# A change to a kernel

A Trainium2 kernel in Tile. Each change is traced through the code before it is run; then its result is given, and at the end why.

## The inputs

From the reference program:

~~~python
D_MODEL = 1024
BATCH = 1
SEQ = 512
DEPTH = 1
DEC_BATCH = 8
DEC_SEQ = 16
PAST_LEN = 512
CHUNK = 64
Q_BLOCK = 128
N_HEADS = D_MODEL // 128
QK_NOPE = 64
QK_ROPE = 32
V_DIM = 64
KV_LORA = D_MODEL // 4
Q_LORA = 3 * KV_LORA
CONV_CH = D_MODEL // 2
CONV_W = 31
D_FF = 4 * D_MODEL
PLE_DIM = 256
ROPE_THETA = 10000.0
RMS_EPS = 1e-6
LN_EPS = 1e-5
SM_SCALE = (QK_NOPE + QK_ROPE) ** -0.5
NEG_INF = -1e30
OFF_KV = Q_LORA
OFF_KR = OFF_KV + KV_LORA
OFF_CONV = OFF_KR + QK_ROPE
OFF_GATE = OFF_CONV + 2 * CONV_CH
IN_W = OFF_GATE + 2 * D_MODEL
kernel_name = 'mla_conformer_parallel_stream_encoder_step'
_drawn_inputs = setup_inputs
def setup_inputs(seed: int = 0) -> dict:
    key = jax.random.key(seed)
    ks = jax.random.split(key, 32)
    f32 = jnp.float32
    L = DEPTH
    def nrm(k, shape, scale):
        return jax.random.normal(k, shape, f32) * scale
    def gain(k, n):
        return 1.0 + 0.1 * jax.random.normal(k, (L, n), f32)
    return {
        'x_prompt': nrm(ks[0], (BATCH, SEQ, D_MODEL), 1.0),
        'x_sample': nrm(ks[1], (DEC_BATCH, DEC_SEQ, D_MODEL), 1.0),
        'p_prompt': nrm(ks[2], (L, BATCH, SEQ, PLE_DIM), 1.0),
        'p_sample': nrm(ks[3], (L, DEC_BATCH, DEC_SEQ, PLE_DIM), 1.0),
        'cache_kv_latent': nrm(ks[4], (L, DEC_BATCH, PAST_LEN, KV_LORA), 1.0),
        'cache_k_rope': nrm(ks[5], (L, DEC_BATCH, PAST_LEN, QK_ROPE), 1.0),
        'cache_conv': nrm(ks[6], (L, DEC_BATCH, CONV_W - 1, CONV_CH), 0.5),
        'norm_mix_g': gain(ks[7], D_MODEL),
        'w_in': nrm(ks[8], (L, D_MODEL, IN_W), D_MODEL ** -0.5),
        'q_norm_g': gain(ks[9], Q_LORA),
        'w_uq': nrm(ks[10], (L, Q_LORA, N_HEADS, QK_NOPE + QK_ROPE), Q_LORA ** -0.5),
        'kv_norm_g': gain(ks[11], KV_LORA),
        'w_uk': nrm(ks[12], (L, KV_LORA, N_HEADS, QK_NOPE), KV_LORA ** -0.5),
        'w_uv': nrm(ks[13], (L, KV_LORA, N_HEADS, V_DIM), KV_LORA ** -0.5),
        'w_attn_out': nrm(ks[14], (L, N_HEADS * V_DIM, D_MODEL), (N_HEADS * V_DIM) ** -0.5),
        'conv_w': nrm(ks[15], (L, CONV_W, CONV_CH), CONV_W ** -0.5),
        'conv_b': nrm(ks[16], (L, CONV_CH), 0.01),
        'conv_ln_g': gain(ks[17], CONV_CH),
        'conv_ln_b': nrm(ks[18], (L, CONV_CH), 0.01),
        'w_conv_out': nrm(ks[19], (L, CONV_CH, D_MODEL), CONV_CH ** -0.5),
        'w_out': nrm(ks[20], (L, D_MODEL, D_MODEL), D_MODEL ** -0.5),
        'norm_ffn_g': gain(ks[21], D_MODEL),
        'w_ff_up': nrm(ks[22], (L, D_MODEL, D_FF), D_MODEL ** -0.5),
        'w_ff_down': nrm(ks[23], (L, D_FF, D_MODEL), D_FF ** -0.5),
        'ple_norm_g': gain(ks[24], D_MODEL),
        'w_ple_gate': nrm(ks[25], (L, D_MODEL, D_MODEL), D_MODEL ** -0.5),
        'w_ple_proj': nrm(ks[26], (L, PLE_DIM, D_MODEL), PLE_DIM ** -0.5),
        'final_norm_g': 1.0 + 0.1 * jax.random.normal(ks[27], (D_MODEL,), f32),
    }
def setup_inputs(seed=0):
    import zlib
    import numpy as np
    out = dict(_drawn_inputs(seed))
    spreads = {}
    factors = {'cache_k_rope': 2.779,
     'q_norm_g': 8.0,
     'conv_b': 8.0,
     'conv_ln_b': 8.0,
     'ple_norm_g': 4.638}
    for name, (base, spread) in spreads.items():
        noise = np.random.default_rng([zlib.crc32(name.encode()), seed]).standard_normal(out[name].shape)
        drawn = base * np.exp(spread * noise) if base else spread * noise
        out[name] = __import__('jax').numpy.asarray(drawn.astype(out[name].dtype))
    for name, factor in factors.items():
        out[name] = (out[name] * factor).astype(out[name].dtype)
    return out
~~~

## The kernel

This version passes the check below. Parts that the changes do not touch are left out, as marked.

~~~python
from contextlib import ExitStack
import concourse.bass as bass
import concourse.tile as tile
from concourse import mybir
from concourse.masks import make_identity
from concourse._compat import with_exitstack
F32 = mybir.dt.float32
F32R = mybir.dt.float32r
AF = mybir.ActivationFunctionType
ALU = mybir.AluOpType
AX = mybir.AxisListType
P = 128
D = 1024
NP_ = 512
NB = 8
NQ = 16
NS = NB * NQ
T = NP_ + NS
HT = T // 2
NT = T // P
H = 8
DN = 64
DR = 32
HALF = DR // 2
C = 256
QL = 768
CC = 512
W = 31
HIST = W - 1
FF = 4096
PLE = 256
EPS = 1e-6
LN_EPS = 1e-5
SM_SCALE = 96 ** -0.5
NEG = -1e30
G_MIX, G_Q, G_KV, G_FFN, G_PLE, G_FIN = 0, 8, 14, 16, 24, 32
LN_G, LN_B, CB, CW = 40, 44, 48, 52
NCOLS = CW + 4 * W
class Slots:
    def __init__(self, pool, prefix, n, cols):
        self.pool, self.prefix, self.cols = pool, prefix, cols
        self.free_ = [f"{prefix}{i}" for i in range(n)]
        self.tag = {}
    def get(self, shape, name, dt=F32):
        tag = self.free_.pop(0)
        t = self.pool.tile(shape, dt, tag=tag, name=name)
        self.tag[id(t)] = (tag, t)
        return t
    def free(self, *ts):
        for t in ts:
            self.free_.append(self.tag.pop(id(t))[0])
@with_exitstack
def encoder_step_kernel(ctx: ExitStack, tc: tile.TileContext, a: dict, o: dict):
    nc = tc.nc
    cpool = ctx.enter_context(tc.tile_pool(name="cpool", bufs=1))
    qpool = ctx.enter_context(tc.tile_pool(name="qpool", bufs=1))
    wraw = ctx.enter_context(tc.tile_pool(name="wraw", bufs=3))
# ... lines 58 to 65 stand in the diff
        return tpool.tile(shape, dt, tag="t", name=name)
# ... lines 67 to 73 stand in the diff
        return ap.rearrange("p (s n) -> p s n", s=2)
    vec = cpool.tile([P, NCOLS], F32, name="vec")
    nc.scalar.dma_start(vec, a["vec"])
    ident = cpool.tile([P, P], F32, name="ident")
    make_identity(nc, ident)
    ones = cpool.tile([P, P], F32, name="ones")
    nc.gpsimd.memset(ones, 1.0)
    pw = cpool.tile([P, 2], F32, name="pw")
    nc.gpsimd.memset(pw[:, 0:1], -0.5)
    nc.gpsimd.memset(pw[:, 1:2], -1.0)
    def col(base, i):
        return vec[:, base + i : base + i + 1]
    jobs = []
# ... lines 87 to 110 left out
    ready = []
    pos = [0]
    def prep():
        if pos[0] >= len(jobs):
            return
        src, cols, nm = jobs[pos[0]]
        pos[0] += 1
        raw = wraw.tile([P, 1024], F32, tag="raw", name=f"raw_{nm}")
        nc.sync.dma_start(raw[:, :cols], src)
        hi = wspl.tile([P, 1024], F32R, tag="hi", name=f"hi_{nm}")
        nc.scalar.activation(hi[:, :cols], raw[:, :cols], AF.Identity)
# ... lines 122 to 137 stand in the diff
    def split(hi, lo, src, g=None):
        if g is None:
            nc.scalar.activation(hi, src, AF.Identity)
            nc.vector.tensor_tensor(out=lo, in0=src, in1=hi.bitcast(F32), op=ALU.subtract)
        else:
            nc.scalar.activation(hi, src, AF.Identity, scale=g)
            nc.vector.scalar_tensor_tensor(
                out=lo, in0=src, scalar=g, in1=hi.bitcast(F32), op0=ALU.mult, op1=ALU.subtract
            )
    def colsum(src, name):
        ps = mm_ps(name)
        for s in range(2):
            nc.tensor.matmul(ps[:, s, :HT], ones, src[:, s * HT : (s + 1) * HT], start=True, stop=True)
        return ps
    def tok_sum(src, name):
        ps = s_ps(name)
        for t in range(NT):
            nc.tensor.matmul(ps[:, t : t + 1], src[:, t * P : (t + 1) * P], ones[:, 0:1], start=True, stop=True)
        return ps[:, :NT]
    def small(name):
# ... lines 158 to 166 stand in the diff
    def spread(out, r, name):
        dg = tmp([P, T], f"dg_{name}")
        nc.vector.tensor_tensor(
            out=dg.rearrange("p (t n) -> p t n", t=NT),
            in0=ident[:, None, :].to_broadcast([P, NT, P]),
            in1=r[:, :, None].to_broadcast([P, NT, P]),
            op=ALU.mult,
        )
        ps = colsum(dg, f"psb_{name}")
        nc.scalar.activation(v2(out), halves(ps), AF.Copy)
    def sqsum(acc, src, first, name):
        if first:
            nc.scalar.activation(acc, src, AF.Square)
        else:
            sq = tmp([P, T], name)
            nc.scalar.activation(sq, src, AF.Square)
            nc.gpsimd.tensor_tensor(out=acc, in0=acc, in1=sq, op=ALU.add)
    def sqsum_ps(acc, ps, first, name):
        if first:
            nc.scalar.activation(v2(acc), halves(ps), AF.Square)
        else:
            sq = tmp([P, T], name)
            nc.scalar.activation(v2(sq), halves(ps), AF.Square)
            nc.gpsimd.tensor_tensor(out=acc, in0=acc, in1=sq, op=ALU.add)
    def big(name):
        t = [[Q.get([P, 4, T], f"{name}{p}{i}", F32R) for i in range(2)] for p in "hl"]
        return t, [(t[0][k // 4][:, k % 4, :], t[1][k // 4][:, k % 4, :]) for k in range(8)]
# ... lines 194 to 226 stand in the diff
        nc.gpsimd.tensor_tensor(out=uP[:, ct, HIST:], in0=ga[:, :NP_], in1=gb[:, :NP_], op=ALU.mult)
        nc.gpsimd.tensor_tensor(
            out=uS[:, ct, :, HIST:],
            in0=ga[:, NP_:].rearrange("p (b q) -> p b q", b=NB),
# ... lines 231 to 236 stand in the diff
        for ct in range(4):
            for j in range(W):
                wj = col(CW, ct * W + j)
                for dst, src in (
                    (acc[:, ct, :NP_], uP[:, ct, j : j + NP_]),
                    (
                        acc[:, ct, NP_:].rearrange("p (b q) -> p b q", b=NB),
                        uS[:, ct, :, j : j + NQ],
                    ),
                ):
                    if j == 0:
                        nc.vector.tensor_scalar(
                            out=dst, in0=src, scalar1=wj, scalar2=col(CB, ct), op0=ALU.mult, op1=ALU.add
                        )
                    else:
                        nc.vector.scalar_tensor_tensor(
                            out=dst, in0=src, scalar=wj, in1=dst, op0=ALU.mult, op1=ALU.add
                        )
                yield
    conv = conv_ops()
    def taps(n):
# ... lines 258 to 301 stand in the diff
        o2 = tmp([P, T], f"o2_{name}")
        t1 = tmp([P, T], f"t1_{name}")
        t2 = tmp([P, T], f"t2_{name}")
        nc.gpsimd.tensor_tensor(out=o1[:n], in0=xa, in1=cs, op=ALU.mult)
        nc.vector.tensor_tensor(out=t1[:n], in0=xb, in1=sn, op=ALU.mult)
        nc.vector.tensor_tensor(out=o1[:n], in0=o1[:n], in1=t1[:n], op=ALU.subtract)
        nc.gpsimd.tensor_tensor(out=o2[:n], in0=xb, in1=cs, op=ALU.mult)
        nc.vector.tensor_tensor(out=t2[:n], in0=xa, in1=sn, op=ALU.mult)
        nc.vector.tensor_tensor(out=o2[:n], in0=o2[:n], in1=t2[:n], op=ALU.add)
        return o1, o2
    o1, o2 = rope_pair(kra[:HALF], krb[:HALF], HALF, "k")
# ... lines 313 to 346 stand in the diff
            nc.scalar.dma_start(
                qT[h // 4][64 + i * HALF : 64 + (i + 1) * HALF, h % 4, :], ot[h * HALF : (h + 1) * HALF]
            )
    for m in range(4):
        ps = mm_ps(f"qn{m}")
        gemm(ps, blocks(slab(), range(6)), cq)
        for j in range(2):
            h = 2 * m + j
            nc.vector.tensor_tensor(
                out=v2(qT[h // 4][:DN, h % 4, :]),
                in0=ps[j * DN : (j + 1) * DN, :, :HT],
                in1=v2(cbc[j * DN : (j + 1) * DN]),
                op=ALU.mult,
            )
        taps(4)
# ... lines 362 to 370 stand in the diff
            nc.vector.tensor_tensor(out=v2(g_), in0=halves(ps), in1=v2(r1), op=ALU.mult)
            nc.scalar.activation(ap[m], g_, AF.Sigmoid)
            taps(6)
        return t, ap
    sc_t, sc = gate("sc")
# ... lines 376 to 405 stand in the diff
    sw = [(swT[0][:, k, :], swT[1][:, k, :]) for k in range(4)]
    for j in range(4):
        sl = slab()
        for i in range(2):
            m = 2 * j + i
            ps = mm_ps(f"co{m}")
            gemm(ps, blocks(sl, range(4 * i, 4 * i + 4)), sw)
            nc.vector.tensor_tensor(out=v2(sc[m]), in0=halves(ps), in1=v2(sc[m]), op=ALU.mult)
    Q.free(*swT)
    wuk = Q.get([DN, H, C], "wukT")
    nc.sync.dma_start(wuk, a["w_ukT"])
    qlat = Q.get([P, 2, NB, H, NQ], "qlat")
    for ct in range(2):
        for g in range(2):
            ps = s_ps(f"qlat{ct}{g}")
            for i in range(4):
                h = 4 * g + i
                nc.tensor.matmul(
                    ps[:, i * NS : (i + 1) * NS],
                    wuk[:, h, ct * P : (ct + 1) * P],
                    qT[g][:DN, i, NP_:],
# ... lines 427 to 435 left out
    wq = Q.get([P, 2560], "wuv_qrs")
# ... lines 437 to 439 left out
    for g in range(2):
        nc.gpsimd.tensor_copy(
            qrs[64:96, :, 4 * g : 4 * g + 4, :],
            qT[g][64:96, :, NP_:].rearrange("p h (b q) -> p b h q", b=NB),
        )
    oT = []
    def softmax(p_ap, s_ap, n, name):
        nm = spool.tile([P, 1], F32, tag="nm", name=f"nm_{name}")
        nc.vector.tensor_reduce(nm, s_ap, axis=AX.X, op=ALU.max, negate=True)
        rs = spool.tile([P, 1], F32, tag="rs", name=f"rs_{name}")
        nc.scalar.activation(p_ap, s_ap, AF.Exp, bias=nm, scale=1.0, accum_out=rs)
        ri = spool.tile([P, 1], F32, tag="ri", name=f"ri_{name}")
        nc.vector.reciprocal(ri, rs)
# ... lines 453 to 468 stand in the diff
            for ct in range(2)
# ... lines 470 to 476 stand in the diff
        for i, (w_, x_, xn) in enumerate(chunks):
            nc.tensor.matmul(ps[:, 0, :], w_, x_, start=i == 0, stop=i == 2)
# ... lines 479 to 497 stand in the diff
                    po[:, ct * P : (ct + 1) * P],
                    latb[:, k, ct * P : (ct + 1) * P],
                    pT[:, k * P : (k + 1) * P],
                    start=k == 0,
                    stop=False,
                )
            nc.tensor.matmul(
# ... lines 505 to 514 stand in the diff
        for h in range(H):
            for ct in range(2):
                nc.tensor.matmul(
                    po[(h % 2) * 64 : (h % 2) * 64 + 64, (h // 2) * P : (h // 2 + 1) * P],
                    wuv[:, ct, h * 64 : (h + 1) * 64],
                    olat[:, ct, h, :],
                    start=ct == 0,
# ... lines 522 to 573 stand in the diff
        for g in range(2):
            nc.gpsimd.tensor_copy(kT[g][64:96], KR[64:96, None, :NP_].to_broadcast([32, 4, NP_]))
        ukh, ukl = slab()
        uvh, uvl = slab()
        passes = ((0, 0), (0, 1), (1, 0))
        for m in range(4):
            ps = s_ps(f"kn{m}")
            for ct in range(2):
                for n_, (i, j) in enumerate(passes):
                    w_ = (ukh, ukl)[i]
                    nc.tensor.matmul(
                        ps,
                        w_[:, (m * 2 + ct) * P : (m * 2 + ct + 1) * P],
                        latHL[:, j, ct, :],
                        start=ct == 0 and n_ == 0,
                        stop=ct == 1 and n_ == 2,
                    )
            for j in range(2):
                h = 2 * m + j
                nc.scalar.activation(kT[h // 4][:DN, h % 4, :], ps[j * DN : (j + 1) * DN, :], AF.Copy)
        vT.append(Q.get([P, 4, H * 64], "vT"))
        for t in range(4):
            ps = s_ps(f"v{t}")
            for ct in range(2):
                for n_, (i, j) in enumerate(passes):
                    w_ = (uvh, uvl)[i]
                    nc.tensor.matmul(
                        ps,
                        latHL[:, j, ct, t * P : (t + 1) * P],
                        w_[:, ct * 512 : (ct + 1) * 512],
                        start=ct == 0 and n_ == 0,
                        stop=ct == 1 and n_ == 2,
# ... lines 606 to 626 stand in the diff
        sl = slab()
        for i in range(2):
            m = 2 * j + i
            ps = mm_ps(f"ao{m}")
            gemm(ps, blocks(sl, range(4 * i, 4 * i + 4)), ot)
            nc.vector.tensor_tensor(out=v2(sa[m]), in0=halves(ps), in1=v2(sa[m]), op=ALU.mult)
            nc.vector.tensor_tensor(out=sa[m], in0=sa[m], in1=sc[m], op=ALU.add)
            split(mg[m][0], mg[m][1], sa[m])
    Q.free(*oT, *sa_t, *sc_t)
# ... lines 636 to 638 left out
    ssum = tmp([P, T], "ssum2")
    for m in range(8):
        xt = tmp([P, T], f"xr{m}")
        nc.sync.dma_start(xt, a["xT"][m * P : (m + 1) * P, :])
        ps = mm_ps(f"wo{m}")
        gemm(ps, blocks(slab(), range(8)), mg)
        nc.vector.tensor_tensor(out=v2(x2[m]), in0=halves(ps), in1=v2(xt), op=ALU.add)
        split(h2[m][0], h2[m][1], x2[m], col(G_FFN, m))
# ... lines 647 to 653 stand in the diff
    chunks = {}
    ssum = None
    for c in range(9):
        if c < 8:
            hi, lo = (Q.get([P, 4, T], f"f{s}{c}", F32R) for s in "hl")
            chunks[c] = (hi, lo)
            for j in range(4):
                ps = mm_ps(f"up{c}_{j}")
                gemm(ps, blocks(slab(), range(8)), h2)
# ... lines 663 to 669 left out
        if c > 0:
            hi, lo = chunks.pop(c - 1)
            xs = [(hi[:, k, :], lo[:, k, :]) for k in range(4)]
            if c == 8:
                h3_t, h3 = big("h3")
                ssum = tmp([P, T], "ssum3")
            for j in range(4):
                sl = slab()
                for i in range(2):
# ... lines 679 to 685 left out
                    if c == 8:
                        nc.vector.tensor_tensor(out=ac[m], in0=ac[m], in1=r2, op=ALU.mult)
                        nc.vector.tensor_tensor(out=x2[m], in0=ac[m], in1=x2[m], op=ALU.add)
                        split(h3[m][0], h3[m][1], x2[m], col(G_PLE, m))
                        sqsum(ssum, x2[m], m == 0, f"sq3{m}")
            Q.free(hi, lo)
    R.free(r2)
    Q.free(*ac_t)
    pe = Q.get([P, 2, T], "pT")
    nc.scalar.dma_start(pe, a["pT"])
    pl = Q.get([P, 4, T], "pHL", F32R)
# ... lines 697 to 715 stand in the diff
    spread(r4, rstd(ssum, D, EPS, "r4", 0), "r4")
    for m in range(8):
        nc.vector.scalar_tensor_tensor(
            out=x2[m], in0=x2[m], scalar=col(G_FIN, m), in1=r4, op0=ALU.mult, op1=ALU.mult
        )
        nc.sync.dma_start(o["y"][m * P : (m + 1) * P, :], x2[m])
_OUTS = {
    "y": (D, T),
    "lat": (C, T),
# ... lines 725 to 728 left out
def _layout(i):
# ... lines 730 to 742 left out
    lat = f["cache_kv_latent"][0]
# ... lines 744 to 790 left out
    pos = np.concatenate([np.arange(NP_), np.tile(512 + np.arange(NQ), NB)]).astype(np.float32)
    inv = np.float32(10000.0) ** (-np.arange(HALF, dtype=np.float32) / np.float32(HALF))
    ang = (pos[None, :] * inv[:, None]).astype(np.float32)
    a["rope"] = np.stack([np.tile(np.cos(ang), (H, 1)), np.tile(np.sin(ang), (H, 1))], 1).astype(np.float32)
    return a
def kernel(**inputs):
# ... lines 797 to 816 left out
    y, lat, kr = g["y"].T, g["lat"].T, g["kr"].T
# ... lines 818 to 829 left out
~~~

## The check

Each version is built for the chip and then run in the instruction-level simulator with its race detector on. The run must end, and the outputs must be finite and agree with the reference within bounds. A version can fail by a data race, a semaphore race, a deadlock, NaN or inf, wrong values, a read of memory that it has not written, or a refusal by the build. The simulator fills memory that was never written with NaN and refuses most reads of bytes that still belong to an earlier tile. Tile gives a tile its slot at its first write; tiles of one tag take their slots in the order in which the code first writes them, while other ready work may be reordered; a deadlock over slots is found when the kernel is built. The race detector takes semaphore waits and drains, with what follows from them, as order. Queue order serves between TensorE's matmuls and transposes, except in the row-tile case below; on another engine it does not order a compute instruction's write after an earlier compute instruction's read, whatever the distance. It also counts as data races, when nothing orders them, two engines on one PSUM bank and 32-partition quadrant, reads included; two matmuls from different row tiles of one tiling mode into one bank and quadrant; and two Pool instructions in which different Q7 cores both read or both write the same 16 partitions, the cores being counted from each operand's start partition. A wait on an engine's compute instruction covers its earlier compute instructions. Most reads of SBUF or PSUM bytes last written under another tensor's name are refused, padding included.

## Change 1, to the kernel above

~~~diff
--- before.py
+++ after.py
@@ -58,8 +58,7 @@
     wspl = ctx.enter_context(tc.tile_pool(name="wspl", bufs=3))
     tpool = ctx.enter_context(tc.tile_pool(name="tpool", bufs=9))
     spool = ctx.enter_context(tc.tile_pool(name="spool", bufs=4))
-    psm = ctx.enter_context(tc.tile_pool(name="psm", bufs=2, space=bass.MemoryType.PSUM))
-    pss = ctx.enter_context(tc.tile_pool(name="pss", bufs=4, space=bass.MemoryType.PSUM))
+    psm = ctx.enter_context(tc.tile_pool(name="psm", bufs=4, space=bass.MemoryType.PSUM))
     Q = Slots(qpool, "q", 14, 2560)
     R = Slots(cpool, "r", 2, 640)
     def tmp(shape, name, dt=F32):
@@ -67,7 +66,7 @@
     def mm_ps(name):
         return psm.tile([P, 2, 512], F32, tag="mm", name=name)
     def s_ps(name):
-        return pss.tile([P, 512], F32, tag="s", name=name)
+        return mm_ps(name)[:, 0, :]
     def halves(ps, m=P):
         return ps[:m, :, :HT]
     def v2(ap):
@@ -122,16 +121,28 @@
         lo = wspl.tile([P, 1024], F32R, tag="lo", name=f"lo_{nm}")
         nc.vector.tensor_tensor(out=lo[:, :cols], in0=raw[:, :cols], in1=hi[:, :cols].bitcast(F32), op=ALU.subtract)
         ready.append((hi, lo))
-    def slab():
-        while len(ready) < 2 and pos[0] < len(jobs):
+    def slab(ahead=2):
+        while len(ready) < ahead and pos[0] < len(jobs):
             prep()
         return ready.pop(0)
-    def gemm(ps, ws, xs, m=P):
+    later = []
+    def after(n, fn):
+        later.append([n, fn])
+    def tick():
+        for p_ in later:
+            p_[0] -= 1
+        due = [p_ for p_ in later if p_[0] <= 0]
+        later[:] = [p_ for p_ in later if p_[0] > 0]
+        for _, fn in due:
+            fn()
+    def gemm(ps, ws, xs, m=P, first=True, last=True):
         n = len(ws)
         for k, ((wh, wl), (xh, xl)) in enumerate(zip(ws, xs)):
-            for w_, x_, st, sp in ((wh, xh, k == 0, False), (wh, xl, False, False), (wl, xh, False, k == n - 1)):
+            for w_, x_, st, sp in ((wh, xh, first and k == 0, False), (wh, xl, False, False), (wl, xh, False, last and k == n - 1)):
                 for s in range(2):
                     nc.tensor.matmul(ps[:m, s, :HT], w_, x_[:, s * HT : (s + 1) * HT], start=st, stop=sp)
+        if last:
+            tick()
     def blocks(sl, idx, m=P):
         hi, lo = sl
         return [(hi[:, i * m : (i + 1) * m], lo[:, i * m : (i + 1) * m]) for i in idx]
@@ -158,9 +169,9 @@
         return spool.tile([P, NT], F32, tag="st", name=name)
     def vpow(out, in_, which):
         nc.gpsimd.tensor_tensor(out=out, in0=in_, in1=pw[:, which : which + 1].to_broadcast([P, NT]), op=ALU.pow)
-    def rstd(ssum, width, eps, name, which=0):
+    def rstd(ssum, width, eps, name, which=0, out=None):
         ps = tok_sum(ssum, f"ps_{name}")
-        r = small(name)
+        r = small(name) if out is None else out
         nc.vector.tensor_scalar(out=r, in0=ps, scalar1=1.0 / width, scalar2=eps, op0=ALU.mult, op1=ALU.add)
         vpow(r, r, which)
         return r
@@ -194,33 +205,18 @@
     def drop(t):
         for p in t:
             Q.free(*p)
+    ctx.enter_context(tc.manual_schedule(engines={mybir.EngineType.PE, mybir.EngineType.SP}))
     uP = Q.get([P, 4, HIST + NP_], "uP")
     uS = Q.get([P, 4, NB, HIST + NQ], "uS")
     acc = Q.get([P, 4, T], "acc")
     hT_t, hT = big("hT")
     r1 = R.get([P, T], "r1")
+    r1c = cpool.tile([P, NT], F32, name="r1c")
+    r1sq = cpool.tile([P, NT], F32, name="r1sq")
     ssum = tmp([P, T], "ssum")
-    for k in range(8):
-        xt = tmp([P, T], f"xt{k}")
-        nc.sync.dma_start(xt, a["xT"][k * P : (k + 1) * P, :])
-        if k == 0:
-            prep()
-        split(hT[k][0], hT[k][1], xt, col(G_MIX, k))
-        sqsum(ssum, xt, k == 0, f"sqx{k}")
-    nc.gpsimd.memset(uP[:, :, 0:HIST], 0.0)
-    nc.scalar.dma_start(uS, a["conv_hist"])
-    r1c = cpool.tile([P, NT], F32, name="r1c")
-    nc.vector.tensor_copy(r1c, rstd(ssum, D, EPS, "r1"))
-    r1sq = cpool.tile([P, NT], F32, name="r1sq")
-    nc.vector.tensor_tensor(out=r1sq, in0=r1c, in1=r1c, op=ALU.mult)
-    spread(r1, r1c, "r1")
-    for ct in range(4):
-        psa = mm_ps(f"glu_a{ct}")
-        gemm(psa, blocks(slab(), range(8)), hT)
+    def glu_out(ct, psa, psb):
         ga = tmp([P, T], f"ga{ct}")
         nc.vector.tensor_tensor(out=v2(ga), in0=halves(psa), in1=v2(r1), op=ALU.mult)
-        psb = mm_ps(f"glu_b{ct}")
-        gemm(psb, blocks(slab(), range(8)), hT)
         gb = tmp([P, T], f"gb{ct}")
         nc.vector.tensor_tensor(out=v2(gb), in0=halves(psb), in1=v2(r1), op=ALU.mult)
         nc.scalar.activation(gb, gb, AF.Sigmoid)
@@ -231,6 +227,36 @@
             in1=gb[:, NP_:].rearrange("p (b q) -> p b q", b=NB),
             op=ALU.mult,
         )
+    psa, psb = mm_ps("glu_a0"), mm_ps("glu_b0")
+    ws = None
+    for k in range(8):
+        xt = tmp([P, T], f"xt{k}")
+        nc.sync.dma_start(xt, a["xT"][k * P : (k + 1) * P, :])
+        if k == 0:
+            ws = blocks(slab(1), range(8)), blocks(slab(1), range(8))
+        split(hT[k][0], hT[k][1], xt, col(G_MIX, k))
+        sqsum(ssum, xt, k == 0, f"sqx{k}")
+        for ps, w_ in zip((psa, psb), ws):
+            gemm(ps, w_[k : k + 1], hT[k : k + 1], first=k == 0, last=k == 7)
+    nc.gpsimd.memset(uP[:, :, 0:HIST], 0.0)
+    nc.sync.dma_start(uS, a["conv_hist"])
+    for ct in range(4):
+        if ct > 0:
+            psa1 = mm_ps(f"glu_a{ct}")
+            gemm(psa1, blocks(slab(), range(8)), hT)
+            if ct == 1:
+                rstd(ssum, D, EPS, "r1", out=r1c)
+                nc.vector.tensor_tensor(out=r1sq, in0=r1c, in1=r1c, op=ALU.mult)
+                psb1 = mm_ps(f"glu_b{ct}")
+                wb = blocks(slab(), range(8))
+                gemm(psb1, wb[:4], hT[:4], last=False)
+                spread(r1, r1c, "r1")
+                gemm(psb1, wb[4:], hT[4:], first=False)
+                glu_out(0, psa, psb)
+            else:
+                psb1 = mm_ps(f"glu_b{ct}")
+                gemm(psb1, blocks(slab(), range(8)), hT)
+            glu_out(ct, psa1, psb1)
     nc.scalar.dma_start(o["conv_p"], uP[:, :, NP_:])
     nc.scalar.dma_start(o["conv_s"], uS[:, :, :, NQ:])
     def conv_ops():
@@ -258,44 +284,56 @@
         for _ in range(n):
             next(conv, None)
     kv = Q.get([P, 4, T], "kv")
-    ssum = tmp([P, T], "ssum_kv")
+    ssum_kv = ssum = tmp([P, T], "ssum_kv")
     for m in range(2):
         ps = mm_ps(f"kv{m}")
         gemm(ps, blocks(slab(), range(8)), hT)
         nc.scalar.activation(v2(kv[:, m, :]), halves(ps), AF.Copy)
         sqsum(ssum, kv[:, m, :], m == 0, f"sqkv{m}")
         taps(4)
-    def joint_rstd(out, ssum, width, name, scale):
+    def joint_rstd(ssum, width, name, scale):
         ps = tok_sum(ssum, f"ps_{name}")
         r = small(name)
         nc.vector.scalar_tensor_tensor(out=r, in0=ps, scalar=1.0 / width, in1=r1sq, op0=ALU.mult, op1=ALU.mult)
         nc.vector.tensor_scalar(out=r, in0=r, scalar1=EPS, scalar2=None, op0=ALU.add)
         vpow(r, r, 0)
         nc.vector.scalar_tensor_tensor(out=r, in0=r, scalar=scale, in1=r1c, op0=ALU.mult, op1=ALU.mult)
-        spread(out, r, name)
+        return r
     keep = Q.get([P, 2560], "keep")
     cos = keep[:, : 2 * T].rearrange("p (i n) -> p i n", i=2)
     latn = keep[:, 1280:1536]
     latS = keep[:, 1536:1792].rearrange("p (c n) -> p c n", c=2)
     KR = keep[:96, 1792:2432]
-    nc.scalar.dma_start(cos, a["rope"])
+    nc.sync.dma_start(cos, a["rope"])
+    latHL = Q.get([P, 2, 2, NP_], "latHL", F32R)
     ps = mm_ps("kr")
+    def kv_stat():
+        r = joint_rstd(ssum_kv, C, "rkv", 1.0)
+        after(1, lambda: kv_norm(r))
+    def kv_norm(r):
+        rkv = tmp([P, T], "rkv")
+        spread(rkv, r, "rkv")
+        for m in range(2):
+            nc.vector.scalar_tensor_tensor(
+                out=kv[:, 2 + m, :], in0=kv[:, m, :], scalar=col(G_KV, m), in1=rkv, op0=ALU.mult, op1=ALU.mult
+            )
+            nc.scalar.dma_start(o["lat"][m * P : (m + 1) * P, :], kv[:, 2 + m, :])
+        split(latHL[:, 0], latHL[:, 1], kv[:, 2:4, :NP_])
+        nc.gpsimd.tensor_copy(latS, kv[:, 2:4, NP_:])
+        after(1, lat_new)
+    def lat_new():
+        ps = s_ps("latnew")
+        for m in range(2):
+            nc.tensor.transpose(ps[:, m * P : (m + 1) * P], kv[:, 2 + m, NP_:], ident)
+        nc.scalar.activation(latn, ps[:, :C], AF.Copy)
+        Q.free(kv)
+    after(1, kv_stat)
     gemm(ps, blocks(slab(), range(8), 64), hT, 64)
-    rkv = tmp([P, T], "rkv")
-    joint_rstd(rkv, ssum, C, "rkv", 1.0)
-    for m in range(2):
-        nc.vector.scalar_tensor_tensor(
-            out=kv[:, 2 + m, :], in0=kv[:, m, :], scalar=col(G_KV, m), in1=rkv, op0=ALU.mult, op1=ALU.mult
-        )
-        nc.scalar.dma_start(o["lat"][m * P : (m + 1) * P, :], kv[:, 2 + m, :])
     taps(4)
-    latHL = Q.get([P, 2, 2, NP_], "latHL", F32R)
-    split(latHL[:, 0], latHL[:, 1], kv[:, 2:4, :NP_])
     kra = tmp([P, T], "kra")
     krb = tmp([P, T], "krb")
     nc.vector.tensor_tensor(out=v2(kra[:HALF]), in0=ps[:HALF, :, :HT], in1=v2(r1[:HALF]), op=ALU.mult)
     nc.vector.tensor_tensor(out=v2(krb[:HALF]), in0=ps[32 : 32 + HALF, :, :HT], in1=v2(r1[32 : 32 + HALF]), op=ALU.mult)
-    kro = tmp([P, T], "kro")
     def rope_pair(xa, xb, n, name):
         cs, sn = cos[:n, 0, :], cos[:n, 1, :]
         o1 = tmp([P, T], f"o1_{name}")
@@ -313,34 +351,33 @@
     for i, ot in enumerate((o1, o2)):
         nc.scalar.dma_start(o["kr"][i * HALF : (i + 1) * HALF, :], ot[:HALF])
         nc.scalar.dma_start(KR[64 + i * HALF : 64 + (i + 1) * HALF, :], ot[:HALF])
-    ps = s_ps("latnew")
-    for m in range(2):
-        nc.tensor.transpose(ps[:, m * P : (m + 1) * P], kv[:, 2 + m, NP_:], ident)
-    nc.scalar.activation(latn, ps[:, :C], AF.Copy)
-    nc.gpsimd.tensor_copy(latS, kv[:, 2:4, NP_:])
-    Q.free(kv)
     cqA = [Q.get([P, 4, T], f"cq{i}", F32R) for i in range(3)]
     cq = [(cqA[0][:, k, :], cqA[1][:, k, :]) for k in range(4)] + [
         (cqA[2][:, k, :], cqA[2][:, 2 + k, :]) for k in range(2)
     ]
     cbc = R.get([P, T], "cbc")
-    ssum = tmp([P, T], "ssum_cq")
+    ssum_cq = ssum = tmp([P, T], "ssum_cq")
     for m in range(6):
         ps = mm_ps(f"cq{m}")
         gemm(ps, blocks(slab(), range(8)), hT)
         split(v2(cq[m][0]), v2(cq[m][1]), halves(ps), col(G_Q, m))
         sqsum_ps(ssum, ps, m == 0, f"sqcq{m}")
         taps(5)
-    joint_rstd(cbc, ssum, QL, "cbc", SM_SCALE)
+    def cq_stat():
+        r = joint_rstd(ssum_cq, QL, "cbc", SM_SCALE)
+        after(1, lambda: spread(cbc, r, "cbc"))
+    after(1, cq_stat)
     qT = [Q.get([96, 4, T], f"qT{i}") for i in range(2)]
     xr = []
+    psq = [mm_ps(f"qr{m}") for m in range(2)]
     for m in range(2):
-        ps = mm_ps(f"qr{m}")
-        gemm(ps, blocks(slab(), range(6)), cq)
+        gemm(psq[m], blocks(slab(), range(6)), cq)
+        taps(4)
+    for m in range(2):
+        ps = psq[m]
         x_ = tmp([P, T], f"qr{m}")
         nc.vector.tensor_tensor(out=v2(x_), in0=halves(ps), in1=v2(cbc), op=ALU.mult)
         xr.append(x_)
-        taps(4)
     o1, o2 = rope_pair(xr[0], xr[1], P, "q")
     for i, ot in enumerate((o1, o2)):
         for h in range(H):
@@ -362,9 +399,11 @@
     Q.free(*cqA)
     R.free(cbc)
     def gate(name):
-        t = [Q.get([P, 4, T], f"{name}{i}") for i in range(2)]
-        ap = [t[m // 4][:, m % 4, :] for m in range(8)]
+        t, ap = [], []
         for m in range(8):
+            if m % 4 == 0:
+                t.append(Q.get([P, 4, T], f"{name}{m // 4}"))
+            ap.append(t[-1][:, m % 4, :])
             ps = mm_ps(f"{name}{m}")
             gemm(ps, blocks(slab(), range(8)), hT)
             g_ = tmp([P, T], f"{name}r{m}")
@@ -376,30 +415,42 @@
     taps(W * 4)
     Q.free(uP, uS)
     swT = [Q.get([P, 4, T], f"sw{i}", F32R) for i in range(2)]
-    s_ = tmp([P, T], "lnsum")
+    lnsum = tmp([P, T], "lnsum")
     s2 = tmp([P, T], "lnsum2")
-    nc.gpsimd.tensor_tensor(out=s_, in0=acc[:, 0, :], in1=acc[:, 1, :], op=ALU.add)
+    nc.gpsimd.tensor_tensor(out=lnsum, in0=acc[:, 0, :], in1=acc[:, 1, :], op=ALU.add)
     nc.vector.tensor_tensor(out=s2, in0=acc[:, 2, :], in1=acc[:, 3, :], op=ALU.add)
-    nc.vector.tensor_tensor(out=s_, in0=s_, in1=s2, op=ALU.add)
-    ps = colsum(s_, "ps_mu")
-    mu = tmp([P, T], "mu")
-    nc.scalar.activation(v2(mu), halves(ps), AF.Copy, scale=1.0 / CC)
-    ssum = tmp([P, T], "ssum_ln")
-    for ct in range(4):
-        nc.vector.tensor_tensor(out=acc[:, ct, :], in0=acc[:, ct, :], in1=mu, op=ALU.subtract)
-        sqsum(ssum, acc[:, ct, :], ct == 0, f"sqln{ct}")
-    rln = tmp([P, T], "rln")
-    spread(rln, rstd(ssum, CC, LN_EPS, "rln"), "rln")
-    for ct in range(4):
-        nc.vector.tensor_tensor(out=acc[:, ct, :], in0=acc[:, ct, :], in1=rln, op=ALU.mult)
-        sg = tmp([P, T], f"sg{ct}")
-        nc.scalar.activation(sg, acc[:, ct, :], AF.Sigmoid, bias=col(LN_B, ct), scale=col(LN_G, ct))
-        nc.gpsimd.tensor_scalar(
-            out=acc[:, ct, :], in0=acc[:, ct, :], scalar1=col(LN_G, ct), scalar2=col(LN_B, ct), op0=ALU.mult, op1=ALU.add
-        )
-        nc.gpsimd.tensor_tensor(out=sg, in0=sg, in1=acc[:, ct, :], op=ALU.mult)
-        split(swT[0][:, ct, :], swT[1][:, ct, :], sg)
-    Q.free(acc)
+    nc.vector.tensor_tensor(out=lnsum, in0=lnsum, in1=s2, op=ALU.add)
+    def ln_center():
+        ps = colsum(lnsum, "ps_mu")
+        mu = tmp([P, T], "mu")
+        nc.scalar.activation(v2(mu), halves(ps), AF.Copy, scale=1.0 / CC)
+        ssum = tmp([P, T], "ssum_ln")
+        for ct in range(4):
+            nc.vector.tensor_tensor(out=acc[:, ct, :], in0=acc[:, ct, :], in1=mu, op=ALU.subtract)
+            sqsum(ssum, acc[:, ct, :], ct == 0, f"sqln{ct}")
+        after(2, lambda: ln_stat(ssum))
+    def ln_stat(ssum):
+        r = rstd(ssum, CC, LN_EPS, "rln")
+        after(1, lambda: ln_out(r))
+    def ln_out(r):
+        rln = tmp([P, T], "rln")
+        spread(rln, r, "rln")
+        for ct in range(4):
+            nc.vector.tensor_tensor(out=acc[:, ct, :], in0=acc[:, ct, :], in1=rln, op=ALU.mult)
+            sg = tmp([P, T], f"sg{ct}")
+            nc.scalar.activation(sg, acc[:, ct, :], AF.Sigmoid, bias=col(LN_B, ct), scale=col(LN_G, ct))
+            nc.gpsimd.tensor_scalar(
+                out=acc[:, ct, :],
+                in0=acc[:, ct, :],
+                scalar1=col(LN_G, ct),
+                scalar2=col(LN_B, ct),
+                op0=ALU.mult,
+                op1=ALU.add,
+            )
+            nc.gpsimd.tensor_tensor(out=sg, in0=sg, in1=acc[:, ct, :], op=ALU.mult)
+            split(swT[0][:, ct, :], swT[1][:, ct, :], sg)
+        Q.free(acc)
+    after(1, ln_center)
     sa_t, sa = gate("sa")
     drop(hT_t)
     R.free(r1)
@@ -453,16 +504,23 @@
         nc.vector.tensor_scalar(out=p_ap, in0=p_ap, scalar1=ri, scalar2=None, op0=ALU.mult)
     NK = 512 + NQ
     st = {}
+    ring_lat = [Q.get([P, 2560], f"ring_lat{i}") for i in range(2)]
+    ring_latT = Q.get([P, 2560], "ring_latT")
+    def samp_load(b):
+        lt = ring_lat[b % 4 // 2]
+        latb = lt[:, b % 2 * 1024 : (b % 2 + 1) * 1024].rearrange("p (k c) -> p k c", k=4)
+        latTb = ring_latT[:, b % 2 * 1024 : (b % 2 + 1) * 1024].rearrange("p (k c) -> p k c", k=2)
+        krb = ring_lat[b % 2][64:96, 2048:2560]
+        nc.sync.dma_start(latTb, a["cache_latT"][b].rearrange("(k p) n -> p k n", p=P))
+        nc.sync.dma_start(krb, a["cache_krT"][b])
+        nc.sync.dma_start(latb, a["cache_lat"][b].rearrange("(k p) c -> p k c", p=P))
+        st["s", b] = (latb, latTb, krb)
+    def new_load(b):
+        ln = wq[:NQ, 2048 + b % 2 * C : 2048 + (b % 2 + 1) * C]
+        nc.sync.dma_start(ln, latn[b * NQ : (b + 1) * NQ, :])
+        st["n", b] = ln
     def samp_a(b):
-        cl = Q.get([P, 2560], f"cache{b}")
-        latb = cl[:, :1024].rearrange("p (k c) -> p k c", k=4)
-        latTb = cl[:, 1024 : 1024 + 2 * 512].rearrange("p (k c) -> p k c", k=2)
-        krb_ = cl[64:96, 2048:2560]
-        nc.sync.dma_start(latb, a["cache_lat"][b].rearrange("(k p) c -> p k c", p=P))
-        nc.sync.dma_start(latTb, a["cache_latT"][b].rearrange("(k p) n -> p k n", p=P))
-        nc.sync.dma_start(krb_, a["cache_krT"][b])
-        ln = spool.tile([NQ, C], F32, tag="ln", bufs=2, name=f"ln{b}")
-        nc.sync.dma_start(ln, latn[b * NQ : (b + 1) * NQ, :])
+        latb, latTb, krb = st["s", b]
         ps = mm_ps(f"ss{b}")
         chunks = [
             (qlat[:, ct, b].rearrange("p h q -> p (h q)"), latTb[:, ct, :], latS[:, ct, b * NQ : (b + 1) * NQ])
@@ -470,7 +528,7 @@
         ] + [
             (
                 qrs[64:96, b].rearrange("p h q -> p (h q)"),
-                krb_,
+                krb,
                 KR[64:96, NP_ + b * NQ : NP_ + (b + 1) * NQ],
             )
         ]
@@ -479,19 +537,21 @@
             nc.tensor.matmul(ps[:, 1, :NQ], w_, xn, start=i == 0, stop=i == 2)
         pb = tmp([P, T], f"p{b}")
         softmax(pb[:, :NK], ps.rearrange("p s n -> p (s n)")[:, :NK], NK, f"s{b}")
-        st["s", b] = (cl, latb, ln, pb)
+        st["s", b] = (latb, pb, ps)
     olat = Q.get([P, 2, H, NS], "olat")
     def samp_b(b):
-        cl, latb, ln, pb = st.pop(("s", b))
-        pt = s_ps(f"pt{b}")
-        pt2 = s_ps(f"ptn{b}")
+        latb, pb, ps = st["s", b]
         for k in range(4):
-            nc.tensor.transpose(pt[:, k * P : (k + 1) * P], pb[:, k * P : (k + 1) * P], ident)
-        nc.tensor.transpose(pt2[:NQ, :P], pb[:, 512:NK], ident)
+            nc.tensor.transpose(ps[:, 1, k * P : (k + 1) * P], pb[:, k * P : (k + 1) * P], ident)
+        nc.tensor.transpose(ps[:NQ, 0, :P], pb[:, 512:NK], ident)
         pT = tmp([P, T], f"pT{b}")
-        nc.scalar.activation(pT[:, :512], pt, AF.Copy)
-        nc.vector.tensor_copy(pT[:NQ, 512:640], pt2[:NQ, :P])
-        po = s_ps(f"po{b}")
+        nc.scalar.activation(pT[:, :512], ps[:, 1, :], AF.Copy)
+        nc.vector.tensor_copy(pT[:NQ, 512:640], ps[:NQ, 0, :P])
+        st["s", b] = (latb, pT, ps)
+    def samp_c(b):
+        latb, pT, ps = st.pop(("s", b))
+        ln = st.pop(("n", b))
+        po = ps[:, 0, 256:512]
         for ct in range(2):
             for k in range(4):
                 nc.tensor.matmul(
@@ -505,10 +565,9 @@
                 po[:, ct * P : (ct + 1) * P], ln[:, ct * P : (ct + 1) * P], pT[:NQ, 512:640], start=False, stop=True
             )
         nc.vector.tensor_copy(
-            olat[:, :, :, b * NQ : (b + 1) * NQ],
-            po[:, : 2 * P].rearrange("p (c h q) -> p c h q", c=2, h=H),
+            olat[:, :, :, b * NQ : (b + 1) * NQ], po.rearrange("p (c h q) -> p c h q", c=2, h=H)
         )
-        Q.free(cl)
+    oT = []
     def samp_out():
         oT.extend(Q.get([P, 4, T], f"oT{i}", F32R) for i in range(2))
         po = s_ps("so")
@@ -522,52 +581,6 @@
                     stop=ct == 1,
                 )
         split(oT[0][:, :, NP_:], oT[1][:, :, NP_:], po.rearrange("p (m n) -> p m n", m=4))
-    def prompt_a(h):
-        ps1, ps2 = mm_ps(f"s1_{h}"), mm_ps(f"s2_{h}")
-        p1, p2 = tmp([P, T], f"p1_{h}"), tmp([P, T], f"p2_{h}")
-        where = {3: (ps1, 0, p1, 0), 0: (ps1, 1, p1, 512), 2: (ps2, 0, p2, 0), 1: (ps2, 1, p2, 384)}
-        out = {}
-        for t in (3, 0, 2, 1):
-            ps, s, p_, off = where[t]
-            nk = (t + 1) * P
-            nc.tensor.matmul(
-                ps[:, s, :nk],
-                qT[h // 4][:, h % 4, t * P : (t + 1) * P],
-                kT[h // 4][:, h % 4, :nk],
-                start=True,
-                stop=True,
-            )
-            nc.vector.memset(ps[0:64, s, nk - 64 : nk], NEG)
-            out[t] = p_[:, off : off + nk]
-            softmax(out[t], ps[:, s, :nk], nk, f"p{h}_{t}")
-        st["p", h] = out
-    def prompt_b(h):
-        pr = st.pop(("p", h))
-        ptA, ptB, ptC = s_ps(f"ptA{h}"), s_ps(f"ptB{h}"), s_ps(f"ptC{h}")
-        where = {0: (ptA, 0), 1: (ptB, 0), 3: (ptB, 384), 2: (ptC, 0)}
-        for t in (3, 0, 2, 1):
-            for k in range(t + 1):
-                ps, off = where[k]
-                nc.tensor.transpose(
-                    ps[:, off + (t - k) * P : off + (t - k + 1) * P], pr[t][:, k * P : (k + 1) * P], ident
-                )
-        pTA, pTB, pTC = tmp([P, T], f"pTA{h}"), tmp([P, T], f"pTB{h}"), None
-        nc.scalar.activation(pTA[:, :512], ptA, AF.Copy)
-        nc.vector.tensor_copy(pTB[:, :512], ptB)
-        pTC = tmp([P, T], f"pTC{h}")
-        nc.scalar.activation(pTC[:, :256], ptC[:, :256], AF.Copy)
-        src = {0: pTA[:, :512], 1: pTB[:, :384], 2: pTC[:, :256], 3: pTB[:, 384:512]}
-        if h % 2 == 0:
-            st["o"] = s_ps(f"o{h}")
-        po = st["o"]
-        r0 = (h % 2) * 64
-        for k in range(4):
-            nc.tensor.matmul(
-                po[r0 : r0 + 64, k * P :], vT[0][:, k, h * 64 : (h + 1) * 64], src[k], start=k == 0, stop=k == 3,
-                skip_group_check=True,
-            )
-        if h % 2 == 1:
-            split(oT[0][:, h // 2, :NP_], oT[1][:, h // 2, :NP_], po)
     kT, vT = [], []
     def prompt_kv():
         kT.extend(Q.get([96, 4, NP_], f"kT{i}") for i in range(2))
@@ -606,21 +619,95 @@
                     )
             nc.vector.tensor_copy(vT[0][:, t, :], ps)
         Q.free(latHL, keep)
-    seq = [("s", b) for b in range(NB)] + [("p", h) for h in range(H)]
-    fa = {"s": samp_a, "p": prompt_a}
-    fb = {"s": samp_b, "p": prompt_b}
-    for i in range(len(seq) + 1):
-        if i < len(seq):
-            fa[seq[i][0]](seq[i][1])
-        if i > 0:
-            k_, n_ = seq[i - 1]
-            fb[k_](n_)
-            if (k_, n_) == ("s", NB - 2):
-                Q.free(qlat)
-                prompt_kv()
-            if (k_, n_) == ("s", NB - 1):
-                samp_out()
-    Q.free(*qT, *kT, *vT, wq, olat)
+    def prompt_a(h, ts):
+        ps = mm_ps(f"sp{h}_{ts[0]}")
+        p_ = tmp([P, T], f"pp{h}_{ts[0]}")
+        off, out = 0, {}
+        for t in ts:
+            nk = (t + 1) * P
+            nc.tensor.matmul(
+                ps[:, 0, off : off + nk],
+                qT[h // 4][:, h % 4, t * P : (t + 1) * P],
+                kT[h // 4][:, h % 4, :nk],
+                start=True,
+                stop=True,
+            )
+            out[t] = off
+            off += nk
+        for t in ts:
+            nk = (t + 1) * P
+            s0 = out[t]
+            nc.vector.memset(ps[0:64, 0, s0 + nk - 64 : s0 + nk], NEG)
+            softmax(p_[:, s0 : s0 + nk], ps[:, 0, s0 : s0 + nk], nk, f"p{h}_{t}")
+        st["p", h, ts] = (ps, p_, out)
+    def prompt_b(h, ts):
+        ps, p_, out = st["p", h, ts]
+        col0, n = {}, 0
+        for k in range(max(ts) + 1):
+            for t in ts:
+                if t >= k:
+                    col0.setdefault(k, n)
+                    nc.tensor.transpose(
+                        ps[:, 1, n : n + P], p_[:, out[t] + k * P : out[t] + (k + 1) * P], ident
+                    )
+                    n += P
+        pT = tmp([P, T], f"pTp{h}_{ts[0]}")
+        half = n // 2
+        nc.scalar.activation(pT[:, :half], ps[:, 1, :half], AF.Copy)
+        nc.vector.tensor_copy(pT[:, half:n], ps[:, 1, half:n])
+        st["p", h, ts] = (ps, pT, col0, n)
+    def prompt_c(h, ts):
+        ps, pT, col0, n = st.pop(("p", h, ts))
+        r0 = h % 2 * 64
+        nq = len(ts) * P
+        for k in range(max(ts) + 1):
+            q0 = max(0, k - ts[0]) * P
+            nc.tensor.matmul(
+                ps[r0 : r0 + 64, 0, q0:nq],
+                vT[0][:, k, h * 64 : (h + 1) * 64],
+                pT[:, col0[k] : col0[k] + nq - q0],
+                start=k == 0,
+                stop=k == max(ts),
+                skip_group_check=True,
+            )
+        c0 = ts[0] * P
+        split(
+            oT[0][r0 : r0 + 64, h // 2, c0 : c0 + nq],
+            oT[1][r0 : r0 + 64, h // 2, c0 : c0 + nq],
+            ps[r0 : r0 + 64, 0, :nq],
+        )
+    samp_load(0)
+    samp_load(1)
+    samp_load(2)
+    new_load(0)
+    samp_a(0)
+    samp_a(1)
+    samp_b(0)
+    for b in range(NB):
+        if b + 1 < NB:
+            new_load(b + 1)
+        if b + 3 < NB:
+            samp_load(b + 3)
+        if b + 2 < NB:
+            samp_a(b + 2)
+        if b == 6:
+            Q.free(qlat, ring_lat[0], ring_latT)
+            prompt_kv()
+        if b + 1 < NB:
+            samp_b(b + 1)
+        samp_c(b)
+    units = [(h, ts) for h in range(H) for ts in ((3,), (0, 1), (2,))]
+    for i in range(3):
+        prompt_a(*units[i])
+    samp_out()
+    prompt_b(*units[0])
+    for i in range(len(units)):
+        if i + 1 < len(units):
+            prompt_b(*units[i + 1])
+        if i + 3 < len(units):
+            prompt_a(*units[i + 3])
+        prompt_c(*units[i])
+    Q.free(*qT, *kT, *vT, wq, olat, ring_lat[1])
     mg_t, mg = big("mg")
     ot = [(oT[0][:, k, :], oT[1][:, k, :]) for k in range(4)]
     for j in range(4):
@@ -647,7 +734,11 @@
         sqsum(ssum, x2[m], m == 0, f"sq2{m}")
     drop(mg_t)
     r2 = R.get([P, T], "r2")
-    spread(r2, rstd(ssum, D, EPS, "r2", 1), "r2")
+    ssum2 = ssum
+    def r2_stat():
+        r = rstd(ssum2, D, EPS, "r2", 1)
+        after(1, lambda: spread(r2, r, "r2"))
+    after(1, r2_stat)
     ac_t = [Q.get([P, 4, T], f"ac{i}") for i in range(2)]
     ac = [ac_t[m // 4][:, m % 4, :] for m in range(8)]
     h3_t = h3 = None
@@ -697,19 +788,22 @@
     split(pl[:, 0:2, :], pl[:, 2:4, :], pe)
     pxs = [(pl[:, k, :], pl[:, 2 + k, :]) for k in range(2)]
     r3 = R.get([P, T], "r3")
-    spread(r3, rstd(ssum, D, EPS, "r3", 0), "r3")
+    ssum3 = ssum
+    def r3_stat():
+        r = rstd(ssum3, D, EPS, "r3")
+        after(1, lambda: spread(r3, r, "r3"))
+    after(1, r3_stat)
     ssum = tmp([P, T], "ssum4")
     for m in range(8):
-        ps = mm_ps(f"pg{m}")
-        gemm(ps, blocks(slab(), range(8)), h3)
-        g_ = tmp([P, T], f"pgr{m}")
-        nc.vector.tensor_tensor(out=v2(g_), in0=halves(ps), in1=v2(r3), op=ALU.mult)
-        nc.scalar.activation(g_, g_, AF.Sigmoid)
+        psg, psp = mm_ps(f"pg{m}"), mm_ps(f"pp{m}")
+        gemm(psg, blocks(slab(), range(8)), h3)
         if m % 4 == 0:
             pp = slab()
-        ps = mm_ps(f"pp{m}")
-        gemm(ps, blocks(pp, range(2 * (m % 4), 2 * (m % 4) + 2)), pxs)
-        nc.vector.tensor_tensor(out=v2(g_), in0=halves(ps), in1=v2(g_), op=ALU.mult)
+        gemm(psp, blocks(pp, range(2 * (m % 4), 2 * (m % 4) + 2)), pxs)
+        g_ = tmp([P, T], f"pgr{m}")
+        nc.vector.tensor_tensor(out=v2(g_), in0=halves(psg), in1=v2(r3), op=ALU.mult)
+        nc.scalar.activation(g_, g_, AF.Sigmoid)
+        nc.vector.tensor_tensor(out=v2(g_), in0=halves(psp), in1=v2(g_), op=ALU.mult)
         nc.vector.tensor_tensor(out=x2[m], in0=x2[m], in1=g_, op=ALU.add)
         sqsum(ssum, x2[m], m == 0, f"sq4{m}")
     r4 = R.get([P, T], "r4")
~~~

### Trace

1. The hunks in the diff's order.
 - Pools: `pss` (tag "s", 4 tiles of one bank) goes. `psm` grows to `bufs=4`, and `s_ps` returns `mm_ps(name)[:, 0, :]`, so every PSUM tile now has tag "mm".
 - `slab(ahead)`, `later`/`after`/`tick`; `gemm` gains `first`, `last` and ends in `tick()`.
 - `rstd` gains `out`.
 - Start: `manual_schedule` for PE and SP. GLU ct=0 is accumulated inside the xT loop in `psa`, `psb`; `glu_out` is deferred, and `r1c`, `r1sq`, `r1` are produced within ct=1.
 - kv, kr, cq: statistics become callbacks; `latHL` is taken earlier; `lat_new` frees `kv`.
 - Gates: lazy `Q.get`; the conv layer norm becomes three callbacks; `acc` is freed in `ln_out`.
 - Samples: `ring_lat`, `ring_latT` replace `cl`; `ln` moves into `wq`; one PSUM tile serves scores, transposes and output.
 - Prompt: 24 units, each on one PSUM tile.
 - Tail: r2, r3 callbacks; `psg`, `psp` pair up.

2. PSUM space. One "mm" tile is [P, 2, 512] F32, which is 4096 bytes per partition, so two banks. Four slots are 16 KiB, the whole 8 banks that the Trainium skill's page on PSUM gives. It fits exactly, with no slot left for anything else.

3. Does any `Q.get` run out of the 14 names, which would stop the trace before scheduling? uP, uS, acc, hT (4) make 7; kv 8, keep 9, latHL 10; cqA 13. `after(1, kv_stat)` is due at the tick of the kr gemm, `kv_norm` at cq0, `lat_new` at cq1, where `Q.free(kv)` gives 12; qT then makes 14. Freeing cqA gives 11, sc 13, freeing uP and uS 11, swT 13, first sa tile 14. `ln_center` runs at sa0, `ln_stat` two ticks later at sa2, `ln_out` at sa3, which frees `acc` before the get at m=4. That again reaches 14 and no more.

4. Later slots: hT and swT gone leaves keep, latHL, qT (2), sc (2), sa (2), that is 8. qlat and wq make 10, the three rings 13, olat 14, provided that `wuk` is freed in the left-out lines 427 to 435, which are not printed. At b=6 three names go and kT (2), vT take them. `Q.free(latHL, keep)` leaves 12, and oT fills 14. The names suffice on that proviso.

5. The first loop. Do the new partial gemms accumulate properly? At k=0 `first=k == 0` gives `start=True` once per half s, and the halves are separate banks. At k=3 no start; at k=7 `last` gives the stop. `psa` and `psb` are different tiles. The callbacks list is empty at k=7, so `tick()` does nothing. The weights come from `slab(1)` twice, taking two of three "hi" slots; the third job needs only the third slot, and a fourth waits for the ct=0 matmuls, all of which are issued earlier on PE. No cycle there.

6. Now "mm" slots, in first-write order through ct=1. `psa` ("glu_a0") takes slot 0 and `psb` ("glu_b0") slot 1, both written at k=0. `psa1` ("glu_a1") takes slot 2 in `gemm(psa1, blocks(slab(), range(8)), hT)`. Then `rstd(ssum, D, EPS, "r1", out=r1c)` calls `tok_sum`, whose `s_ps` is an "mm" tile: slot 3. Its only reader is the `tensor_scalar` into `r1c`, so slot 3 is released soon after.

7. `psb1 = mm_ps(f"glu_b{ct}")` is first written by `gemm(psb1, wb[:4], hT[:4], last=False)`. It takes slot 3 after that release. Live now: glu_a0, glu_b0, glu_a1, glu_b1, four out of four.

8. Next is `spread(r1, r1c, "r1")`. It calls `ps = colsum(dg, f"psb_{name}")`, and `colsum` begins with `ps = mm_ps(name)`. This is a sixth tile of the tag and a fifth live one. Which of the four can be released before its first matmul?
 - glu_a0: read by `out=v2(ga), in0=halves(psa), in1=v2(r1)` in `glu_out(0, psa, psb)`.
 - glu_b0: read by the same call with `in1=v2(r1)`.
 - glu_a1 and glu_b1: read in `glu_out(ct, psa1, psb1)`, likewise with `v2(r1)`.
 `r1` is written only by `nc.scalar.activation(v2(out), halves(ps), AF.Copy)` in that very `spread`, which reads the tile still lacking a slot.

9. Could another order break the circle? First writes of one tag keep code order, so psb_r1 cannot precede glu_b1, and PE is in manual order besides. Even after that, glu_b1 still needs `gemm(psb1, wb[4:], hT[4:], first=False)`, coded after the spread. Could `r1` be read stale instead? Its tile has no earlier write, and the readers come after the `spread` in the code, so Tile makes them depend on its activation. The circle is: psb_r1 waits for a slot, the slot for `glu_out`, `glu_out` for r1, r1 for psb_r1. In the old code the sum ran before any GLU tile existed, and tok_sum used the separate "s" pool.

10. The remaining places, briefly. The callback spread of rkv comes after gemms whose readers need no such result. The qr pair holds two tiles while `spread(cbc, r, "cbc")` runs in the tick of qr1: cq_stat fires at qr0, giving one tile for tok_sum, then one for the spread, within four. For r2 and r3 at most two tiles wait. The sample ring for b=3 uses `krb` from `ring_lat[1]`, whose columns 2048:2560 last served b=1, with `samp_a(1)` issued earlier; Tile orders that by its access history.

11. Weighing: the slot circle of steps 6 to 9 is certain on every schedule and falls at the start of the kernel. No space or naming fault comes before it in the printed lines. The forecast is that the build finds a deadlock over the "mm" slots at the r1 `spread`.

Verdict before the run: it deadlocks (chance of passing: 4 in 100).

### Result

The version deadlocked.

~~~text
DeadlockException: Deadlock detected!
Tile hi_w_glu_6_470 (needed by I-471, InstActivation from kernel.py::120) is waiting for a slot of tag 'hi' of pool 'wspl' (bufs=3); all of that tag's slots are held by hi_w_glu_3_276, hi_w_glu_4_340, hi_w_glu_5_415.
Tile psb_r1_370 (needed by I-371, InstMatmult from kernel.py::161) is waiting for a slot of tag 'mm' of pool 'psm' (bufs=4); all of that tag's slots are held by glu_a0_101, glu_a1_267, glu_b0_102, glu_b1_337.
Tile raw_w_kv_1_651 (needed by I-652, InstDMACopy from kernel.py::118) is waiting for a slot of tag 'raw' of pool 'wraw' (bufs=3); all of that tag's slots are held by raw_w_glu_6_468, raw_w_glu_7_530, raw_w_kv_0_585.
If the tiles on a line above must be live at the same time, raise bufs= for their tag or give some of them another tag.
  line 906, in kernel: with _tile.TileContext(nc) as tc:
~~~

## Trying a fix

Steps 6 to 9 found it: `psb_r1_370` waits for an "mm" slot while glu_a0, glu_b0, glu_a1 and glu_b1 hold all four. The spread must precede glu_b1's first write. Separately, `samp_load(2)` overwrites batch 0's `latTb` and `krb` before `samp_a(0)`; it moves behind that call.

~~~diff
--- before.py
+++ after.py
@@ -244,17 +244,15 @@
         if ct > 0:
             psa1 = mm_ps(f"glu_a{ct}")
-            gemm(psa1, blocks(slab(), range(8)), hT)
+            wa = blocks(slab(), range(8))
+            gemm(psa1, wa[:4], hT[:4], last=False)
             if ct == 1:
                 rstd(ssum, D, EPS, "r1", out=r1c)
                 nc.vector.tensor_tensor(out=r1sq, in0=r1c, in1=r1c, op=ALU.mult)
-                psb1 = mm_ps(f"glu_b{ct}")
-                wb = blocks(slab(), range(8))
-                gemm(psb1, wb[:4], hT[:4], last=False)
+            gemm(psa1, wa[4:], hT[4:], first=False)
+            if ct == 1:
                 spread(r1, r1c, "r1")
-                gemm(psb1, wb[4:], hT[4:], first=False)
                 glu_out(0, psa, psb)
-            else:
-                psb1 = mm_ps(f"glu_b{ct}")
-                gemm(psb1, blocks(slab(), range(8)), hT)
+            psb1 = mm_ps(f"glu_b{ct}")
+            gemm(psb1, blocks(slab(), range(8)), hT)
             glu_out(ct, psa1, psb1)
     nc.scalar.dma_start(o["conv_p"], uP[:, :, NP_:])
@@ -679,7 +677,7 @@
     samp_load(0)
     samp_load(1)
-    samp_load(2)
     new_load(0)
     samp_a(0)
+    samp_load(2)
     samp_a(1)
     samp_b(0)
~~~

With glu_a0, glu_b0 and glu_a1 held, the token sum and then psb_r1 use the fourth slot in turn; glu_b1 follows. Half of glu_a1's matmuls still stand between statistic and spread. Elsewhere the "mm" count reaches four but not five. The parity rings now reload only after their readers. The left-out lines and a race in the samples or prompt units remain the risk, so passing is likely but not certain. Chance of passing: 82 in 100.

The patched version passed the check.

The run confirms that the patched version builds and passes the check; it was not run on a chip. The patch cures the fault for the check, and the half gemm between statistic and `spread` remains, now glu_a1's. It gives up issuing batch 2's load ahead of `samp_a(0)`. No run tested that hunk alone, so its need is read from the code. The printed lines show no further place to mend.

## Why change 1 failed

The deciding rule comes from the task's check: a tile takes its slot at its first write, and first writes of one tag keep code order. Before the change, the spread of r1 wrote its "mm" tile before any GLU tile was written, and its readers needed no GLU tile. The 'hi' and 'raw' lines only follow: PE's manual order keeps glu_b1's second half behind the blocked matmul, so its weights keep a slot, and the later raws wait unread.

On a chip. The build stops while the instructions are being ordered, so no program exists and nothing reaches a chip.

The trace in hindsight. The forecast was right. Steps 6 to 8 decided it, and step 9's reading of order is borne out by the message.

Step 4 rests on `wuk` being freed in left-out lines, and step 10's two-tile count for r2 also passes over left-out readers.

Step 10 was too brief: it tried the ring at b=3 only. In the prologue `samp_load(2)` precedes `samp_a(0)`, yet batches 0 and 2 share `ring_latT[:, 0:1024]` and the same key rows of `ring_lat[0]`, so batch 0 would likely meet batch 2's keys. The failing build stopped before any values existed, so no run showed this. The patched version issues `samp_load(2)` after `samp_a(0)`.

To carry over. When PSUM pools are merged or a normalisation is moved among the matmuls it scales, count the live tiles of the tag at the moment the statistic needs its own slot. Where they fill all its slots, check that at least one holder can be released without that statistic. When a ring is indexed by parity, check its prologue as well as its loop.
